# A change to a kernel

A Trainium2 kernel in raw Bass. Each change is traced through the code before it is run; then its result is given, and at the end why.

## The inputs

From the reference program:

~~~python
D_MODEL = 1024
BATCH = 1
SEQ = 256
DEPTH = 2
HEAD_DIM = 64
DIL_PATTERNS = ((128, 1), (512, 4), (2048, 16))
DIL_HEADS_PER_GROUP = 4
DIL_HEADS = len(DIL_PATTERNS) * DIL_HEADS_PER_GROUP
DIL_QBLOCK = 64
NA_HEADS = 8
GRID_W = 64
NA_ROWS_MAX = 8
NA_COLS = 16
NA_QCOLS = 16
D_FF = 2816
ROPE_THETA = 10000.0
RMS_EPS = 1e-6
NEG_INF = -1e30
DIL_QKV = 3 * DIL_HEADS * HEAD_DIM
NA_QKV = 3 * NA_HEADS * HEAD_DIM
IN_WIDTH = DIL_QKV + NA_QKV + 2 * D_MODEL
kernel_name = 'hybrid_dilated_neighbourhood_macaron'
_drawn_inputs = setup_inputs
def setup_inputs(seed: int = 0) -> dict:
    key = jax.random.key(seed)
    ks = jax.random.split(key, 14)
    f32 = jnp.float32
    def normal(k, shape, scale):
        return jax.random.normal(k, shape, f32) * scale
    def gain(k, shape):
        return 1.0 + 0.05 * jax.random.normal(k, shape, f32)
    return {
        'x': normal(ks[0], (BATCH, SEQ, D_MODEL), 1.0),
        'ffn1_norm': gain(ks[1], (DEPTH, D_MODEL)),
        'ffn1_w_up': normal(ks[2], (DEPTH, D_MODEL, 2 * D_FF), D_MODEL ** -0.5),
        'ffn1_w_down': normal(ks[3], (DEPTH, D_FF, D_MODEL), D_FF ** -0.5),
        'mix_norm': gain(ks[4], (DEPTH, D_MODEL)),
        'w_in': normal(ks[5], (DEPTH, D_MODEL, IN_WIDTH), D_MODEL ** -0.5),
        'na_rel_bias': normal(ks[6], (DEPTH, NA_HEADS, 2 * NA_ROWS_MAX - 1, 2 * NA_COLS - 1), 0.1),
        'w_branch_a': normal(ks[7], (DEPTH, DIL_HEADS_PER_GROUP * HEAD_DIM, D_MODEL), (DIL_HEADS_PER_GROUP * HEAD_DIM) ** -0.5),
        'w_branch_b': normal(ks[8], (DEPTH, NA_HEADS * HEAD_DIM, D_MODEL), (NA_HEADS * HEAD_DIM) ** -0.5),
        'w_out': normal(ks[9], (DEPTH, D_MODEL, D_MODEL), D_MODEL ** -0.5),
        'ffn2_norm': gain(ks[10], (DEPTH, D_MODEL)),
        'ffn2_w_up': normal(ks[11], (DEPTH, D_MODEL, 2 * D_FF), D_MODEL ** -0.5),
        'ffn2_w_down': normal(ks[12], (DEPTH, D_FF, D_MODEL), D_FF ** -0.5),
        'final_norm': gain(ks[13], (D_MODEL,)),
    }
def setup_inputs(seed=0):
    import zlib
    import numpy as np
    out = dict(_drawn_inputs(seed))
    spreads = {}
    factors = {'mix_norm': 3.63, 'na_rel_bias': 3.984}
    for name, (base, spread) in spreads.items():
        noise = np.random.default_rng([zlib.crc32(name.encode()), seed]).standard_normal(out[name].shape)
        drawn = base * np.exp(spread * noise) if base else spread * noise
        out[name] = jnp.asarray(drawn.astype(out[name].dtype))
    for name, factor in factors.items():
        out[name] = (out[name] * factor).astype(out[name].dtype)
    return out
~~~

## The kernel

This version passes the check below. Parts that the changes do not touch are left out, as marked.

~~~python
from contextlib import ExitStack
import concourse.bass as bass
import numpy as np
from concourse import mybir
ALU = mybir.AluOpType
ACT = mybir.ActivationFunctionType
F32 = mybir.dt.float32
F32R = mybir.dt.float32r
BF16 = mybir.dt.bfloat16
P = 128
SEQ = 256
TT = SEQ // P
D = 1024
KT = D // P
DEPTH = 2
D_FF = 2816
HD = 64
HALF = HD // 2
DIL_PATTERNS = ((128, 1), (512, 4), (2048, 16))
GROUPS = len(DIL_PATTERNS)
GROUP_HEADS = 4
DIL_HEADS = GROUPS * GROUP_HEADS
NA_HEADS = 8
HEADS = DIL_HEADS + NA_HEADS
GRID_W = 64
NA_COLS = 16
REL_ROWS, REL_COLS = 15, 31
DIL_W = DIL_HEADS * HD
STRIDE = DIL_PATTERNS[1][1]
RUN = SEQ // STRIDE
assert all(d % STRIDE == 0 for _, d in DIL_PATTERNS[1:]) and P % RUN == 0
NA_W = NA_HEADS * HD
NA_AT = 3 * DIL_W
GATE_AT = NA_AT + 3 * NA_W
EPS = 1e-6
NEG_INF = -1e30
NB = 512
GAP = 1920
UNIT = 2048
RING = 3
FC = 256
CHUNKS = D_FF // FC
F_UNITS = 3 * CHUNKS
M_UNITS = 30
L_UNITS = 2 * F_UNITS + M_UNITS
F1_AT, M_AT, F2_AT = 0, F_UNITS, F_UNITS + M_UNITS
assert F_UNITS % RING == 0 and M_UNITS % RING == 0
PHASES = 3
PAIRS = HEADS // 2
DIL_PAIRS = DIL_HEADS // 2
NA_BLOCKS = GRID_W // NA_COLS
NA_KCOLS = 2 * NA_COLS
ROWS_N = SEQ // GRID_W
NA_KEYS = ROWS_N * NA_KCOLS
NA_Q = SEQ // NA_BLOCKS
QUARTER = P // 4
REL_SPAN = 2 * ROWS_N - 1
STRIP = (REL_SPAN - 1) * REL_COLS + NA_KCOLS + NA_COLS
NA_KINDS = 3
KIND = (0, 1, 1, 2)
assert NA_COLS * NA_HEADS == P and NA_KEYS == P and 2 * NA_Q == P and NA_BLOCKS == 2 * TT
V_AT, VC_AT, NQ_AT, G_AT, BA_AT, BB_AT, O_AT = 6, 8, 9, 15, 23, 24, 26
PROJ_CHUNKS = 12
QK_CHUNKS = (0, 1, 2, 5, 6)
Y_AT = 22
C_MASK = 0
C_BLOCK = C_MASK + TT * SEQ
C_NAMASK = C_BLOCK + (GROUPS - 1) * P
C_COS = C_NAMASK + GRID_W
C_SIN = C_COS + TT * HALF
C_IDENT = C_SIN + TT * HALF
C_ALL = C_IDENT + P
def chunk_steps(i):
    if i < 4:
        return (2 * i, 2 * i + 1)
    if i == 4:
        return (VC_AT,)
    return (NQ_AT + 2 * (i - 5), NQ_AT + 2 * (i - 5) + 1)
def step_chunk(m):
    for i in range(PROJ_CHUNKS):
        if m in chunk_steps(i):
            return i, chunk_steps(i).index(m)
    return None, 0
SCORES_AT = {9: (0,), 10: (1,), 11: (2, 3), 13: (4, 5), 16: (6, 7), 18: (8, 9)}
TURN_AT = {10: 0, 11: 1, 12: 2, 14: 4, 17: 6, 19: 8}
TURN_MID = {12: 3, 14: 5, 17: 7, 19: 9}
VALUES_AT = {12: (1,), 13: (2, 3), 16: (4, 5), 18: (6, 7), 20: (8, 9)}
VALUES_MID = {10: (0,)}
MIX_AT = 19
def first_of(p):
    return p if p < 2 else p // 2 * 2
def end_of(p):
    return p + 1 if p < 2 else p // 2 * 2 + 2
def build(nc, x_in, gains, w_up, w_down, w_in, rel_bias, w_a, w_b, w_out, consts, out):
    bias_rows = nc.dram_tensor("bias_rows", [DEPTH, P, NA_HEADS, TT, NA_KEYS], F32, kind="Internal").ap()
    bias_strips = nc.dram_tensor("bias_strips", [DEPTH, P, STRIP], F32, kind="Internal").ap()
    bias_kinds = nc.dram_tensor("bias_kinds", [P, NA_KINDS, DEPTH, REL_SPAN * NA_KCOLS], F32, kind="Internal").ap()
    v_rows = nc.dram_tensor("v_rows", [DEPTH, SEQ, NA_W], F32, kind="Internal").ap()
    with ExitStack() as ctx:
        def sb(name, shape, dt=F32):
            return ctx.enter_context(nc.sbuf_tensor(name, shape, dt))
        def sem(name):
            return ctx.enter_context(nc.semaphore(name))
        sb("gap", [P, GAP // 4])
        raw = [sb(f"raw{i}", [P, UNIT]) for i in range(RING)]
        w_hi = [sb(f"w_hi{i}", [P, UNIT], F32R) for i in range(RING)]
# ... lines 107 to 138 left out
        gainT = sb("gainT", [P, DEPTH * PHASES * KT])
        na_mask = sb("na_mask", [P, NA_KINDS, NA_KCOLS])
        a_hi = a_both[:, :, 0, :]
        a_lo = a_both[:, :, 1, :]
# ... lines 143 to 146 left out
        flat_probs = probs[:, :, :, :].rearrange("p a t k -> p (a t k)")
        def blocks(flat, i):
            return flat[:, i * NB:(i + 1) * NB].rearrange("p (b s) -> p b s", b=2)
        u_low, u_sum, tanh_u, v_low = (blocks(flat_gates, 4 + i) for i in range(4))
# ... lines 151 to 165 left out
        banks = [ctx.enter_context(nc.psum_tensor(f"banks{i}", [P, 2, NB], F32)) for i in range(4)]
        bank = [banks[i // 2][:, i % 2, :] for i in range(8)]
        U_BANKS, V_BANKS = banks[0], banks[1]
        TR = (2, 3, 4, 6)
        ROWS = 7
        ACC = ((4, 5), (6, 7))
        PROJ = ((0, 1), (4, 5))
        SC = (6, 7)
        PT, OB = 2, 3
        YT = (6, 7, 2)
        BANK_A = ((0, 1), (6, 7))
        BANK_B = ((4, 2), (5, 3))
        MT = (0, 1)
# ... lines 179 to 182 left out
        gain_loaded = sem("gain_loaded")
        gain_rows_loaded = sem("gain_rows_loaded")
        gain_turned = sem("gain_turned")
        gainT_ready = sem("gainT_ready")
        bias_spread = [sem(f"bias_spread{l}") for l in range(DEPTH)]
        strips_written = sem("strips_written")
        na_mask_loaded = sem("na_mask_loaded")
        kinds_loaded = sem("kinds_loaded")
        kinds_masked = sem("kinds_masked")
        kinds_written = sem("kinds_written")
        v_written = sem("v_written")
        v_near_loaded = sem("v_near_loaded")
        bias_loaded = sem("bias_loaded")
        raw_arrived = [sem(f"raw_arrived{i}") for i in range(RING)]
        hi_done = sem("hi_done")
        first_arrived = sem("first_arrived")
        part_arrived = [sem(f"part_arrived{h}") for h in range(4)]
        part_hi = sem("part_hi")
        part_lo = sem("part_lo")
        lo_done = sem("lo_done")
        split_free = sem("split_free")
        x_updated = sem("x_updated")
        xg_ready = sem("xg_ready")
        xT_done = sem("xT_done")
        xT_hi = sem("xT_hi")
        xT_lo = sem("xT_lo")
        squares_done = sem("squares_done")
        pool_chain = sem("pool_chain")
        end_mean = sem("end_mean")
        numbers_set = sem("numbers_set")
        rstd_ready = sem("rstd_ready")
        rows_turned = sem("rows_turned")
        rows_ready = sem("rows_ready")
        u_low_done = sem("u_low_done")
        u_read = sem("u_read")
        u_scaled = sem("u_scaled")
        tanh_done = sem("tanh_done")
# ... lines 220 to 262 left out
        GROUP4 = ((0, 0), (1, 0), (0, 1), (1, 1))
        GROUP_END = ((0, 0), (0, 1), (1, 0), (1, 1))
        LAST = DEPTH * PHASES
        def groups(ph):
            return GROUP_END if ph == LAST else GROUP4
        def residues(rows):
            return rows.rearrange("(j r) d -> r j d", r=STRIDE)
        def stream_part(tile, r):
            at = r * RUN % P
            return tile[at:at + RUN, r * RUN // P, :]
        def yT_parts(yT, j):
            src = bank[YT[j]][:, :].rearrange("p (f s) -> p f s", f=2)
            if j == 0:
                return [(yT[:, 0:2, :], src)]
            return [(by_residue(yT[:, 2 * j + f, :]), by_block(src[:, f, :])) for f in range(2)]
        def keys(h):
            return SEQ if h < GROUP_HEADS else P
        def head_part(flat, h, t):
            at = h % 4 * SEQ + t * P
            return flat[:, at:at + P]
        def score_at(h, t):
            return t * SEQ if h < GROUP_HEADS else h // 2 % 2 * SEQ + t * P
        def probs_part(h, t):
            return probs[:, h % 2, t, :] if h < GROUP_HEADS else head_part(flat_probs, h, t)
        def product_at(h, t):
            return ((h // 2 % 2 if h >= GROUP_HEADS else 0) * 2 * TT + h % 2 * TT + t) * HD
        def turned_bank(h):
            if keys(h) == SEQ:
                return bank[PT + h % 2][:, 0:SEQ * TT]
            return bank[PT][:, h % 2 * SEQ:(h % 2 + 1) * SEQ]
        def first_key_col(c):
            return min(max(c * NA_COLS - NA_COLS // 2, 0), GRID_W - NA_KCOLS)
        def by_block(flat):
            return flat.rearrange("p (c g s) -> p g c s", c=NA_BLOCKS, s=NA_COLS // STRIDE)
        def by_residue(flat):
            return flat.rearrange("p (g c s) -> p g c s", c=NA_BLOCKS, s=NA_COLS // STRIDE)
        def unit_used(eng, l, at, u, c=None):
            n = l * L_UNITS + at + u + 1 + RING
            eng.wait_ge(split_free, n if c is None else n + c * 3)
        def load_x(eng, g):
            t, n = GROUP4[g]
            runs = x[:, t, n * NB:(n + 1) * NB]
            for i in range(P // RUN):
                r = t * (P // RUN) + i
                eng.dma_start(runs[i * RUN:(i + 1) * RUN, :], residues(x_in)[r, :, n * NB:(n + 1) * NB]).then_inc(x_loaded[g], 16)
        def x_ready(eng, ph, g):
            if ph == 0:
                eng.wait_ge(x_loaded[g], 16 * P // RUN)
            else:
                eng.wait_ge(x_updated, (ph - 1) * 4 + g + 1)
# ... lines 313 to 315 left out
            def unit(n, slot, parts):
                sp.wait_ge(lo_done, n + 1)
                for dst, src in parts(raw[slot]):
                    sp.dma_start(dst, src).then_inc(raw_arrived[slot], 16)
            def up_unit(f, l, c, a):
                src = w_up[f].rearrange("l (k p) n -> l p k n", p=P)
                def parts(place):
                    to = place[:, :].rearrange("p (k n) -> p k n", n=FC)
                    for h in range(2):
                        cols = src[:, :, 4 * h:4 * h + 4, a * D_FF:(a + 1) * D_FF]
                        yield to[:, 4 * h:4 * h + 4, :], cols[l, :, :, bass.ts(c, FC)]
                return parts
            def rows_unit(w, l, k0):
                src = w.rearrange("l (k p) n -> l p k n", p=P)
                def parts(place):
                    for j in range(2):
                        yield place[:, j * D:(j + 1) * D], src[l, :, k0 + j, :]
                return parts
            def down_unit(f, l, c):
                rows = w_down[f].rearrange("l (k p) n -> l k p n", p=P)
                def parts(place):
                    for j in range(2):
                        yield place[:, j * D:(j + 1) * D], rows[l, c * 2 + j, :, :]
                return parts
            def cols_unit(l, c0, a):
                src = w_in.rearrange("l (k p) n -> l p k n", p=P)
                def parts(place):
                    to = place[:, :].rearrange("p (k n) -> p k n", n=NB)
                    for j in range(2):
                        k = 4 * a + 2 * j
                        yield to[:, 2 * j:2 * j + 2, :], src[l, :, k:k + 2, c0:c0 + NB]
                return parts
            def qk_unit(l, g, a):
                src = w_in.rearrange("l (k p) n -> l p k n", p=P)
                w = GROUP_HEADS * HD
                def parts(place):
                    to = place[:, :].rearrange("p (k n) -> p k n", n=NB)
                    for j in range(2):
                        c0 = j * DIL_W + g * w
                        yield to[:, :, j * w:(j + 1) * w], src[l, :, 4 * a:4 * a + 4, c0:c0 + w]
                return parts
            def last_v_unit(l):
                src = w_in.rearrange("l (k p) n -> l p k n", p=P)
                c0 = 2 * DIL_W + NB
                def parts(place):
                    to = place[:, :].rearrange("p (k n) -> p k n", n=DIL_W - NB)
                    for j in range(2):
                        yield to[:, 4 * j:4 * j + 4, :], src[l, :, 4 * j:4 * j + 4, c0:NA_AT]
                return parts
            def first_part(a, h):
                src = w_up[0].rearrange("l (k p) n -> l p k n", p=P)
                to = raw[a][:, :].rearrange("p (k n) -> p k n", n=FC)
                for k in (4 * h, 4 * h + 2):
                    arrived = first_arrived if (a, k) == (0, 0) else part_arrived[2 * a + h]
                    sp.dma_start(to[:, k:k + 2, :], src[0, :, k:k + 2, a * D_FF:a * D_FF + FC]).then_inc(arrived, 16)
            def feed_forward(f, l, at):
                n0 = l * L_UNITS + at
                if n0 > 0:
                    unit(n0, 0, up_unit(f, l, 0, 0))
                    unit(n0 + 1, 1, up_unit(f, l, 0, 1))
                with sp.Fori(1, CHUNKS) as c:
                    unit(n0 + c * 3 - 1, 2, up_unit(f, l, c, 0))
                    unit(n0 + c * 3, 0, up_unit(f, l, c, 1))
                    unit(n0 + c * 3 + 1, 1, down_unit(f, l, c - 1))
                unit(n0 + F_UNITS - 1, 2, down_unit(f, l, CHUNKS - 1))
# ... lines 381 to 425 left out
        def _(pool):
            for tile, number in ((minus_half, -0.5), (eps4, 4 * EPS)):
                pool.memset(tile, number).then_inc(numbers_set, 1)
            def norm_factors(ph):
                pool.wait_ge(squares_done, ph * 4 + 4)
                pool.tensor_tensor(mean_sq4, half_sums[:, 0, :], half_sums[:, 1, :], ALU.add).then_inc(pool_chain, 1)
                pool.wait_ge(pool_chain, ph * 4 + 1)
                pool.tensor_tensor(mean_sq4, mean_sq4, eps4, ALU.add).then_inc(pool_chain, 1)
                pool.wait_ge(pool_chain, ph * 4 + 2)
                pool.tensor_tensor(half_rstd, mean_sq4, minus_half, ALU.pow).then_inc(pool_chain, 1)
                pool.wait_ge(pool_chain, ph * 4 + 3)
                pool.tensor_tensor(rstd, half_rstd, half_rstd, ALU.add).then_inc(pool_chain, 1)
                pool.wait_ge(pool_chain, ph * 4 + 4)
                pool.tensor_tensor(half_rstd2, rstd, half_rstd, ALU.mult).then_inc(rstd_ready, 1)
            pool.wait_ge(numbers_set, 2)
            norm_factors(0)
# ... lines 442 to 461 left out
            for i in range(NA_KINDS):
                part = kinds[:, i, :, :, :].rearrange("p l d k -> p (l d) k")
                more = na_mask[:, i, :].unsqueeze(1).to_broadcast([P, DEPTH * REL_SPAN, NA_KCOLS])
                pool.tensor_tensor(part, part, more, ALU.add).then_inc(kinds_masked, 1)
            pool.wait_ge(kinds_masked, NA_KINDS)
            pool.dma_start(bias_kinds.rearrange("p i l y -> p (i l y)"),
# ... lines 468 to 482 left out
            for l in range(DEPTH):
# ... lines 484 to 494 left out
                wts = mix_d[:, :, :].rearrange("p g j -> p (g j)").unsqueeze(2).to_broadcast([P, DIL_HEADS * TT, HD])
                pool.tensor_tensor(oh, oh, wts, ALU.mult).then_inc(mix_part, 1)
                pool.wait_ge(mix_part, l * 2 + 1)
                og = [o_dil[:, g * GROUP_HEADS:(g + 1) * GROUP_HEADS, :, :] for g in range(GROUPS)]
# ... lines 499 to 509 left out
        def _(act):
# ... lines 511 to 514 left out
            def hi(l, at, u, c=None):
                slot = (at + u) % RING
                n = l * L_UNITS + at + u
                turn = l * (L_UNITS // RING) + (at + u) // RING + 1
                if c is not None:
                    n = n + c * 3
                    turn = turn + c
                act.wait_ge(raw_arrived[slot], (turn if slot == 2 else turn - 1) * 32)
                act.wait_ge(split_free, n + 1)
                act.activation(w_hi[slot][:, :], raw[slot][:, :], ACT.Copy).then_inc(hi_done, 1)
            def transposed_hi(ph, g):
                t, n = GROUP4[g]
                act.wait_ge(xT_done, ph * 4 + g + 1)
                for j in range(4):
                    k = 4 * n + j
                    upper = act.activation(a_hi[:, k, t * P:(t + 1) * P], bank[TR[g]][:, j * P:(j + 1) * P], ACT.Copy,
                                           scale=gainT[:, ph * KT + k:ph * KT + k + 1])
                upper.then_inc(xT_hi, 1)
            def sum_squares(ph, g):
                t, n = groups(ph)[g]
                x_ready(act, ph, g)
                if g >= 2:
                    act.wait_ge(squares_done, ph * 4 + g - 1)
                act.activation(squares[:, g % 2 * NB:(g % 2 + 1) * NB], x[:, t, n * NB:(n + 1) * NB], ACT.Square,
                               scale=(1 if ph == LAST else 2) * D ** -0.5,
                               accum_out=half_sums[:, n, t:t + 1]).then_inc(squares_done, 1)
# ... lines 541 to 557 left out
            def next_hi(l, f, at):
                if f == 0 or l < DEPTH - 1:
                    hi(l, at, F_UNITS)
            def feed_forward(l, f, at):
# ... lines 562 to 567 left out
                def u_lower(c):
                    if isinstance(c, int) and c == 0:
                        unit_used(act, l, at, 0)
                    else:
                        unit_used(act, l, at, -1, c)
                    act.activation(u_low, U_BANKS[:, :, SEQ:2 * SEQ], ACT.Copy).then_inc(u_low_done, 1)
                def v_lower(c):
                    if isinstance(c, int) and c == 0:
                        unit_used(act, l, at, 1)
                    else:
                        unit_used(act, l, at, 0, c)
                    act.activation(v_low, V_BANKS[:, :, SEQ:2 * SEQ], ACT.Copy).then_inc(v_low_done, 1)
                def tanh(c):
                    act.wait_ge(u_scaled, ff * CHUNKS + c + 1)
                    act.activation(tanh_u, u_sum, ACT.Tanh).then_inc(tanh_done, 1)
                def hT_upper(c, dst):
                    act.wait_ge(hT_done, ff * CHUNKS + c + 1)
                    act.activation(dst, hT, ACT.Copy).then_inc(hT_hi_done, 1)
                u_lower(0)
                hi(l, at, 3)
                v_lower(0)
                act.wait_ge(rows_turned, ff + 1)
                act.activation(half_rstd_rows, bank[ROWS][:, 0:SEQ], ACT.Copy).then_inc(rows_ready, 1)
                hi(l, at, 4)
                tanh(0)
# ... lines 593 to 607 left out
            def mixer(l):
                ph = l * PHASES + 1
                input_begin(l, ph, M_AT)
                for m in range(M_UNITS):
# ... lines 612 to 616 left out
                    if i is not None and chunk_steps(i)[-1] == m - 1:
# ... lines 618 to 621 left out
                        for t in range(TT):
# ... lines 623 to 627 left out
                            if i >= 8:
                                g0 = (i - 8) * NB
                                act.activation(gates[:, t, g0:g0 + NB], src[:, :], ACT.Tanh,
                                               scale=half_rstd[:, t:t + 1]).then_inc(gates_done, 1)
                                continue
                            w = NB
# ... lines 634 to 637 left out
                            else:
                                dst = qk_raw[:, t, :]
                            act.activation(dst, src[:, 0:w], ACT.Copy, scale=rstd[:, t:t + 1]).then_inc(proj_read, 1)
                    for p in SCORES_AT.get(m, ()):
                        for hh in range(2):
# ... lines 643 to 649 left out
                    for j, i in enumerate(QK_CHUNKS):
                        if m == chunk_steps(i)[-1] + 2:
                            act.wait_ge(qkT_done, l * 5 + j + 1)
                            for s in range(2):
# ... lines 654 to 660 left out
                                if i == 5:
# ... lines 662 to 664 left out
                                    turned.then_inc(qkT_read, 1)
                                    continue
                                act.activation(dst, ft, ACT.Copy, scale=HD ** -0.5 if is_q else 1.0).then_inc(qkT_read, 1)
                    if m == MIX_AT:
                        act.wait_ge(mix_exp_in, l + 1)
                        act.activation(mix_e[:, :, :], mix_d[:, :, :], ACT.Exp).then_inc(mix_exp, 1)
                    if m == Y_AT:
                        for j in range(3):
                            act.wait_ge(yT_done, l * 3 + j + 1)
                            for dst, src in yT_parts(yT_hi, j):
                                half = act.activation(dst, src, ACT.Copy)
                            half.then_inc(yT_hi_done, 1)
                    if m == O_AT - 1:
                        for g, (t, n) in enumerate(GROUP4):
                            act.wait_ge(mT_done, l * 4 + g + 1)
                            act.activation(a_hi[:, 4 * n:4 * n + 4, t * P:(t + 1) * P],
                                           bank[MT[g % 2]][:, :].rearrange("p (k s) -> p k s", k=4),
                                           ACT.Copy).then_inc(mT_hi, 1)
            def first_quarter_hi(q):
                act.wait_ge((first_arrived, part_arrived[0])[q], 16)
                part = slice(q * NB, (q + 1) * NB)
                act.activation(w_hi[0][:, part], raw[0][:, part], ACT.Copy).then_inc(part_hi, 1)
            def first_hi(a, h):
                act.wait_ge(part_arrived[2 * a + h], 32)
                half = act.activation(w_hi[a][:, h * D:(h + 1) * D], raw[a][:, h * D:(h + 1) * D], ACT.Copy)
                half.then_inc(part_hi if h == 0 else hi_done, 1)
            act.wait_ge(warm_set, 1)
            act.activation(credits[:, 2 * RING:2 * RING + 1], warm[:, 0:1], ACT.Copy)
            act.wait_ge(gainT_ready, 1)
            transposed_hi(0, 0)
            transposed_hi(0, 1)
            first_quarter_hi(0)
            first_quarter_hi(1)
            first_hi(1, 0)
            sum_squares(0, 0)
            transposed_hi(0, 2)
            sum_squares(0, 1)
            first_hi(0, 1)
            transposed_hi(0, 3)
            first_hi(1, 1)
            sum_squares(0, 2)
            sum_squares(0, 3)
            act.dma_start(cst[:, 0:C_IDENT], consts[:, 0:C_IDENT]).then_inc(consts_loaded, 16)
            for l in range(DEPTH):
                feed_forward(l, 0, F1_AT)
                mixer(l)
                feed_forward(l, 1, F2_AT)
            for t in range(TT):
                for n in range(2):
                    sum_squares(LAST, 2 * t + n)
                act.wait_ge(rstd_ready, LAST + t + 1)
                act.wait_ge(xg_ready, 2 * t + 1)
                act.activation(xg[:, t, 0:NB], xg[:, t, 0:NB], ACT.Copy, scale=rstd[:, t:t + 1]).then_inc(left_ready, 1)
                act.wait_ge(left_ready, t + 1)
                act.wait_ge(result_ready, t + 1)
                r = t * P // RUN + 1
                act.dma_start(residues(out)[r, :, :], stream_part(xg, r)).then_inc(out_written, 16)
            act.wait_ge(out_written, 16 * STRIDE)
        @block.vector
        def _(dve):
# ... lines 725 to 727 left out
            def lo(l, at, u, c=None):
                slot = (at + u) % RING
                n = l * L_UNITS + at + u
                if c is not None:
                    n = n + c * 3
                dve.wait_ge(hi_done, n + 1)
                dve.tensor_tensor(w_lo[slot][:, :], raw[slot][:, :], w_hi[slot][:, :].bitcast(F32),
                                  ALU.subtract).then_inc(lo_done, 1)
            def update(l, ph, end, g):
                t, n = groups(ph)[g]
                if g < 3:
                    dve.wait_ge(acc_done, (ph - 1) * 3 + g + 1)
                else:
                    unit_used(dve, l, end, -1)
                part = x[:, t, n * NB:(n + 1) * NB]
                factor = 0.5 if (ph - 1) % PHASES == 1 else half_rstd[:, t:t + 1]
                dve.scalar_tensor_tensor(part, bank[ACC[t][n]][:, :], factor, part, ALU.mult, ALU.add).then_inc(x_updated, 1)
            def scaled(g):
                t, n = groups(LAST)[g]
                dve.wait_ge(x_updated, (LAST - 1) * 4 + g + 1)
                dve.tensor_tensor(xg[:, t, n * NB:(n + 1) * NB], x[:, t, n * NB:(n + 1) * NB],
                                  gain[:, n * NB:(n + 1) * NB], ALU.mult).then_inc(xg_ready, 1)
            def transposed_lo(ph, g):
                t, n = GROUP4[g]
                dve.wait_ge(xT_hi, ph * 4 + g + 1)
                for j in range(4):
                    k = 4 * n + j
                    lower = dve.scalar_tensor_tensor(a_lo[:, k, t * P:(t + 1) * P], bank[TR[g]][:, j * P:(j + 1) * P],
                                                     gainT[:, ph * KT + k:ph * KT + k + 1],
                                                     a_hi[:, k, t * P:(t + 1) * P].bitcast(F32), ALU.mult, ALU.subtract)
                lower.then_inc(xT_lo, 1)
            def input_groups(l, ph, at):
                update(l, ph, at, 0)
                update(l, ph, at, 1)
                transposed_lo(ph, 0)
                transposed_lo(ph, 1)
                update(l, ph, at, 2)
                update(l, ph, at, 3)
                lo(l, at, 1)
                transposed_lo(ph, 2)
                if at == M_AT:
                    lo(l, at, 2)
                transposed_lo(ph, 3)
            def end_groups(l):
                dve.wait_ge(gain_loaded, 16)
                for t in range(TT):
# ... lines 774 to 782 left out
                    dve.tensor_scalar(xg[:, t, NB:2 * NB], xg[:, t, NB:2 * NB], rstd[:, t:t + 1], None,
                                      ALU.mult).then_inc(result_ready, 1)
            def next_lo(l, f, at):
                if f == 0 or l < DEPTH - 1:
                    lo(l, at, F_UNITS)
            def feed_forward(l, f, at):
# ... lines 789 to 792 left out
                def u_add(c):
                    dve.wait_ge(u_low_done, ff * CHUNKS + c + 1)
                    dve.tensor_tensor(u_sum, U_BANKS[:, :, 0:SEQ], u_low, ALU.add).then_inc(u_read, 1)
                def u_scale(c):
                    dve.wait_ge(u_read, ff * CHUNKS + c + 1)
                    dve.tensor_tensor(u_sum, u_sum, half_rstd_rows.unsqueeze(1).to_broadcast([P, 2, SEQ]),
                                      ALU.mult).then_inc(u_scaled, 1)
                def gate(c):
                    dve.wait_ge(tanh_done, ff * CHUNKS + c + 1)
                    dve.scalar_tensor_tensor(tanh_u, tanh_u, 1.0, u_sum, ALU.add, ALU.mult).then_inc(gated_done, 1)
                def v_add(c):
                    dve.wait_ge(v_low_done, ff * CHUNKS + c + 1)
                    dve.tensor_tensor(v_low, V_BANKS[:, :, 0:SEQ], v_low, ALU.add).then_inc(v_read, 1)
                def product(c):
                    dve.wait_ge(v_read, ff * CHUNKS + c + 1)
                    dve.wait_ge(gated_done, ff * CHUNKS + c + 1)
                    dve.tensor_tensor(hT, tanh_u, v_low, ALU.mult).then_inc(hT_done, 1)
                def hT_lower(c, dst, upper):
                    dve.wait_ge(hT_hi_done, ff * CHUNKS + c + 1)
                    dve.tensor_tensor(dst, hT, upper.bitcast(F32), ALU.subtract).then_inc(hT_lo_done, 1)
                lo(l, at, 2)
                u_add(0)
# ... lines 815 to 840 left out
            def rope(l, i):
# ... lines 842 to 848 left out
                for j, (half, turn) in enumerate(((0, c), (1, s), (1, c), (0, s))):
                    dve.tensor_tensor(rope_tmp[:, j], heads[:, :, :, half, :], turn, ALU.mult).then_inc(rope_part, 1)
                for half, op in ((0, ALU.subtract), (1, ALU.add)):
                    dve.wait_ge(rope_part, l * 12 + 4 * i + 2 * half + 2)
# ... lines 853 to 868 left out
            def masked(l, h):
# ... lines 870 to 892 left out
                dve.wait_ge(scores_read, l * HEADS + h + 1)
                dve.tensor_scalar(neg_top[:, h, :], top[:, h, :], -1.0, None, ALU.mult).then_inc(neg_top_done, 1)
            def products_read(l, p):
                at = product_at(2 * p, 0)
# ... lines 897 to 908 left out
                dve.tensor_tensor(dst, src, rden[:, :, :].unsqueeze(3).to_broadcast([P, 2, TT, HD]),
                                  ALU.mult).then_inc(o_read, 1)
            def mix_weights(l):
                n = [0]
                tops = top[:, 0:DIL_HEADS, :].rearrange("p (g h) t -> p g (h t)", g=GROUPS)
                dens = den[:, 0:DIL_HEADS, :].rearrange("p (g h) t -> p g (h t)", g=GROUPS)
                def chained(ins):
                    ins.then_inc(mix_chain, 1)
                    n[0] += 1
                    dve.wait_ge(mix_chain, l * 6 + n[0])
# ... lines 919 to 921 left out
                dve.tensor_tensor(mix_d[:, :, :], tops, peak.unsqueeze(1).to_broadcast([P, GROUPS, GROUP_HEADS * TT]),
                                  ALU.subtract).then_inc(mix_exp_in, 1)
                dve.wait_ge(mix_exp, l + 1)
                chained(dve.tensor_tensor(mix_d[:, :, :], mix_e[:, :, :], dens, ALU.mult))
# ... lines 926 to 928 left out
                dve.tensor_tensor(mix_d[:, :, :], mix_e[:, :, :],
                                  mix[:, 4, :].unsqueeze(1).to_broadcast([P, GROUPS, GROUP_HEADS * TT]),
                                  ALU.mult).then_inc(mix_ready, 1)
            def merge(l):
                dve.wait_ge(a_read, l * 4 + 4)
                for g, (t, n) in enumerate(GROUP4):
# ... lines 935 to 940 left out
                    dve.scalar_tensor_tensor(from_b, gates[:, t, D + n * NB:D + (n + 1) * NB], 1.0,
                                             bank[BANK_B[t][n]][:, :], ALU.add, ALU.mult).then_inc(b_read, 1)
                    if g >= 2:
                        merged_lo(l, g - 2)
                    dve.wait_ge(b_read, l * 4 + g + 1)
                    part = merged[:, t, n * NB:(n + 1) * NB]
                    dve.tensor_tensor(part, part, from_b, ALU.add).then_inc(merged_done, 1)
            def mixer(l):
                ph = l * PHASES + 1
                input_groups(l, ph, M_AT)
                dve.wait_ge(consts_loaded, 16)
                for m in range(M_UNITS):
# ... lines 953 to 980 left out
                                half = dve.tensor_tensor(dst, src, upper.bitcast(F32), ALU.subtract)
                            half.then_inc(yT_lo_done, 1)
                    if m == BA_AT:
                        dve.wait_ge(gates_done, l * 8 + 8)
                        for g, (t, n) in enumerate(GROUP4):
                            if g < 3:
                                dve.wait_ge(a_done, l * 3 + g + 1)
                            else:
                                unit_used(dve, l, M_AT, BA_AT)
                            dve.scalar_tensor_tensor(merged[:, t, n * NB:(n + 1) * NB], gates[:, t, n * NB:(n + 1) * NB], 1.0,
                                                     bank[BANK_A[t][n]][:, :], ALU.add, ALU.mult).then_inc(a_read, 1)
            def merged_lo(l, g):
                t, n = GROUP4[g]
                dve.wait_ge(mT_hi, l * 4 + g + 1)
                dve.tensor_tensor(a_lo[:, 4 * n:4 * n + 4, t * P:(t + 1) * P],
                                  bank[MT[g % 2]][:, :].rearrange("p (k s) -> p k s", k=4),
                                  a_hi[:, 4 * n:4 * n + 4, t * P:(t + 1) * P].bitcast(F32),
                                  ALU.subtract).then_inc(mT_lo, 1)
            def first_quarter_lo(q):
                dve.wait_ge(part_hi, q + 1)
                part = slice(q * NB, (q + 1) * NB)
                dve.tensor_tensor(w_lo[0][:, part], raw[0][:, part], w_hi[0][:, part].bitcast(F32),
                                  ALU.subtract).then_inc(part_lo, 1)
            def first_lo(a, h):
                part = slice(h * D, (h + 1) * D)
                if h == 0:
                    dve.wait_ge(part_hi, 3)
                else:
                    dve.wait_ge(hi_done, a + 1)
                half = dve.tensor_tensor(w_lo[a][:, part], raw[a][:, part], w_hi[a][:, part].bitcast(F32), ALU.subtract)
                half.then_inc(part_lo if h == 0 else lo_done, 1)
            dve.wait_ge(gain_turned, 1)
            dve.tensor_copy(gainT[:, :], bank[5][:, 0:LAST * KT]).then_inc(gainT_ready, 1)
            dve.wait_ge(gainT_ready, 1)
            transposed_lo(0, 0)
            transposed_lo(0, 1)
            first_quarter_lo(0)
            first_quarter_lo(1)
            first_lo(1, 0)
            transposed_lo(0, 2)
            first_lo(0, 1)
            transposed_lo(0, 3)
            first_lo(1, 1)
            for l in range(DEPTH):
                feed_forward(l, 0, F1_AT)
                mixer(l)
                feed_forward(l, 1, F2_AT)
            end_groups(DEPTH - 1)
        @block.tensor
        def _(pe):
            def product(dst, s_hi, s_lo, m_hi, m_lo, start, stop):
                pe.matmul(dst, s_hi, m_hi, start=start, stop=False)
                pe.matmul(dst, s_hi, m_lo, start=False, stop=False)
                return pe.matmul(dst, s_lo, m_hi, start=False, stop=stop)
            def split_ready(l, at, u, c=None):
                n = l * L_UNITS + at + u
                if c is not None:
                    n = n + c * 3
                pe.wait_ge(lo_done, n + 1 + RING)
            def cols(slot, t, a, dst, start, stop, js=range(4), nk=4):
                w = UNIT // nk
                for j in js:
                    k = nk * a + j
                    mm = product(dst[:, 0:w], a_hi[:, k, t * P:(t + 1) * P], a_lo[:, k, t * P:(t + 1) * P],
                                 w_hi[slot][:, j * w:(j + 1) * w], w_lo[slot][:, j * w:(j + 1) * w],
                                 start and j == 0, stop and j == nk - 1)
                return mm
            def rows(slot, s_hi, s_lo, k0, t, n, dst, start, stop):
                for j in range(2):
                    at = j * D + n * NB
                    mm = product(dst[:, :], s_hi[:, k0 + j, t * P:(t + 1) * P], s_lo[:, k0 + j, t * P:(t + 1) * P],
                                 w_hi[slot][:, at:at + NB], w_lo[slot][:, at:at + NB], start and j == 0, stop and j == 1)
                return mm
            def spin(n):
                for _ in range(n):
                    pe.matmul(bank[7][:, :], warm[:, 0:P], warm[:, :], start=True, stop=True)
            def input_transposes(ph, g):
                t, n = GROUP4[g]
                x_ready(pe, ph, g)
                for j in range(4):
                    c = n * NB + j * P
                    tr = pe.transpose(bank[TR[g]][:, j * P:(j + 1) * P], x[:, t, c:c + P], ident)
                tr.then_inc(xT_done, 1)
            def input_products(l, ph, at, part):
                for a in range(2):
                    split_ready(l, at, a)
                    for t in range(TT):
                        pe.wait_ge(xT_lo, ph * 4 + 2 * a + t + 1)
                        part(a, t, (0, 1))
                        if a == 0:
                            input_transposes(ph, t + 2)
                        part(a, t, (2, 3))
            def up(slot, pair, ks, between=None, blocks=(0, 1)):
                for b in blocks:
                    if b == 1 and between is not None:
                        between()
                    for k in ks:
                        at = k * FC + b * P
                        w = w_hi[slot][:, at:at + P]
                        both = a_both[:, k, :, :].rearrange("p h s -> p (h s)")
                        if k == 0:
                            mm = pe.matmul(pair[:, b, :], w, both, start=True, stop=False)
                        mm = pe.matmul(pair[:, b, 0:SEQ], w_lo[slot][:, at:at + P], a_hi[:, k, :], start=False, stop=False)
                        if k > 0:
                            mm = pe.matmul(pair[:, b, :], w, both, start=False, stop=k == KT - 1)
                return mm
            FIRST, SECOND = range(0, KT // 2), range(KT // 2, KT)
            def turn_rows(l, ph):
                pe.wait_ge(rstd_ready, ph + 1)
                for t in range(TT):
                    tr = pe.transpose(bank[ROWS][:, t * P:(t + 1) * P], half_rstd[:, t:t + 1].to_broadcast([P, P]), ident)
                tr.then_inc(rows_turned, 1)
            def first_products(l, ph, at):
                if ph == 0:
                    for g in range(1, 3):
                        input_transposes(0, g)
                        spin(5)
                    pe.wait_ge(xT_lo, 2)
                    for b in range(2):
                        for q in range(2):
                            pe.wait_ge(part_lo, q + 1)
                            up(0, U_BANKS, (2 * q, 2 * q + 1), blocks=(b,))
                    input_transposes(0, 3)
                    pe.wait_ge(part_lo, 3)
                else:
                    split_ready(l, at, 0)
                    pe.wait_ge(xT_lo, ph * 4 + 2)
                    up(0, U_BANKS, FIRST, lambda: input_transposes(ph, 2))
                    input_transposes(ph, 3)
                    split_ready(l, at, 1)
                up(1, V_BANKS, FIRST)
                split_ready(l, at, 0)
                pe.wait_ge(xT_lo, ph * 4 + 4)
                up(0, U_BANKS, SECOND).then_inc(split_free, 1)
                if ph > 0:
                    turn_rows(l, ph)
                split_ready(l, at, 1)
                up(1, V_BANKS, SECOND).then_inc(split_free, 1)
                if ph == 0:
                    turn_rows(l, ph)
            def feed_forward(l, f, at):
# ... lines 1122 to 1124 left out
                def down(c, slot, s_hi, s_lo, start):
                    pe.wait_ge(hT_lo_done, done + c + 1)
                    for g, (t, n) in enumerate(GROUP4):
                        mm = rows(slot, s_hi, s_lo, 0, t, n, bank[ACC[t][n]], start, False)
                    mm.then_inc(split_free, 1)
                def up_pair(c):
                    split_ready(l, at, -1, c)
                    pe.wait_ge(u_read, done + c)
                    up(2, U_BANKS, range(KT)).then_inc(split_free, 1)
                    split_ready(l, at, 0, c)
                    pe.wait_ge(v_read, done + c)
                    up(0, V_BANKS, range(KT)).then_inc(split_free, 1)
                first_products(l, ph, at)
                def chunk(c, first):
                    up_pair(c)
                    split_ready(l, at, 1, c)
                    down(c - 1, 1, hT_hi, hT_lo, first)
# ... lines 1142 to 1146 left out
                def group(slot, s_hi, s_lo, g, stop):
                    t, n = order[g]
                    return rows(slot, s_hi, s_lo, 0, t, n, bank[ACC[t][n]], False, stop)
# ... lines 1150 to 1162 left out
            def next_transposes(ph, g):
                if ph < LAST:
                    input_transposes(ph, g)
            def qk_transposes(l, j, i):
                if i < GROUPS:
                    pe.wait_ge(rope_done, (l * GROUPS + i + 1) * 2)
                    src = qk_rot
                else:
                    pe.wait_ge(proj_read, l * 16 + 2 * i + 2)
                    src = qk_raw
                for f in range(4):
                    for t in range(TT):
                        at = (f % 2) * SEQ + t * P
                        tr = pe.transpose(bank[PROJ[i % 2][f // 2]][:, at:at + P], src[:, t, f * P:(f + 1) * P], ident)
                tr.then_inc(qkT_done, 1)
# ... lines 1178 to 1200 left out
            def turn_probs(l, h):
                pe.wait_ge(exp_done, l * HEADS + h + 1)
                if h >= 2:
                    pe.wait_ge(probsT_read, l * HEADS + h // 2 * 2)
                if h == 3:
                    pe.wait_ge(o_read, l * PAIRS + 1)
                for k in range(keys(h) // P):
                    for t in range(TT):
                        part = probs_part(h, t)[:, k * P:(k + 1) * P]
                        tr = pe.transpose(turned_bank(h)[:, k * SEQ + t * P:k * SEQ + (t + 1) * P], part, ident)
                tr.then_inc(probsT_done, 1)
# ... lines 1212 to 1245 left out
                def first_chunk(a, t, js):
                    mm = cols((M_AT + a) % RING, t, a, bank[PROJ[0][t]], a == 0, a == 1, js)
                    if js[-1] < 3:
                        return
                    if t == 1:
                        mm.then_inc(split_free, 1)
                    elif a == 1:
                        mm.then_inc(proj_done, 1)
                def merged_transposes(g):
                    t, n = GROUP4[g]
                    pe.wait_ge(merged_done, l * 4 + g + 1)
                    if g >= 2:
                        pe.wait_ge(mT_lo, l * 4 + g - 1)
                    for j in range(4):
                        c = n * NB + j * P
                        tr = pe.transpose(bank[MT[g % 2]][:, j * P:(j + 1) * P], merged[:, t, c:c + P], ident)
                    tr.then_inc(mT_done, 1)
# ... lines 1263 to 1339 left out
                def group(j, g, start, stop):
                    t, n = GROUP4[g]
                    return rows((M_AT + O_AT + j) % RING, a_hi, a_lo, 2 * j, t, n, bank[ACC[t][n]], start, stop)
# ... lines 1343 to 1375 left out
_INS = ["ffn1_w_up", "ffn1_w_down", "ffn2_w_up", "ffn2_w_down", "w_in", "na_rel_bias", "w_branch_a", "w_branch_b", "w_out"]
# ... lines 1377 to 1397 left out
    parts.append(np.eye(P, dtype=np.float32))
    return np.concatenate(parts, axis=1)
def kernel(**inputs):
# ... lines 1401 to 1408 left out
    ap = {name: nc.dram_tensor(f"{name}_dram", a.shape, F32, kind="ExternalInput").ap() for name, a in arrays.items()}
    out = nc.dram_tensor("out_dram", (SEQ, D), F32, kind="ExternalOutput").ap()
# ... lines 1411 to 1415 left out
~~~

## The check

Each version is built for the chip and then run in the instruction-level simulator with its race detector on. The run must end, and the outputs must be finite and agree with the reference within bounds. A version can fail by a data race, a semaphore race, a deadlock, NaN or inf, wrong values, a read of memory that it has not written, or a refusal by the build. The simulator fills memory that was never written with NaN and refuses most reads of bytes that still belong to an earlier tile.

## Change 1, to the kernel above

~~~diff
--- before.py
+++ after.py
@@ -198,6 +198,9 @@
         first_arrived = sem("first_arrived")
         part_arrived = [sem(f"part_arrived{h}") for h in range(4)]
         part_hi = sem("part_hi")
+        quarter_hi = sem("quarter_hi")
+        pair_hi = sem("pair_hi")
+        pair_lo = sem("pair_lo")
         part_lo = sem("part_lo")
         lo_done = sem("lo_done")
         split_free = sem("split_free")
@@ -680,10 +683,17 @@
                             act.activation(a_hi[:, 4 * n:4 * n + 4, t * P:(t + 1) * P],
                                            bank[MT[g % 2]][:, :].rearrange("p (k s) -> p k s", k=4),
                                            ACT.Copy).then_inc(mT_hi, 1)
-            def first_quarter_hi(q):
-                act.wait_ge((first_arrived, part_arrived[0])[q], 16)
-                part = slice(q * NB, (q + 1) * NB)
-                act.activation(w_hi[0][:, part], raw[0][:, part], ACT.Copy).then_inc(part_hi, 1)
+            def second_quarter_hi():
+                act.wait_ge(part_arrived[0], 16)
+                act.activation(w_hi[0][:, NB:2 * NB], raw[0][:, NB:2 * NB], ACT.Copy).then_inc(part_hi, 1)
+            def pair_of_two_hi(g, h):
+                t, n = GROUP4[g]
+                act.wait_ge(xT_done, g + 1)
+                for j in (2 * h, 2 * h + 1):
+                    k = 4 * n + j
+                    upper = act.activation(a_hi[:, k, t * P:(t + 1) * P], bank[TR[g]][:, j * P:(j + 1) * P], ACT.Copy,
+                                           scale=gainT[:, k:k + 1])
+                upper.then_inc(pair_hi if h == 0 else xT_hi, 1)
             def first_hi(a, h):
                 act.wait_ge(part_arrived[2 * a + h], 32)
                 half = act.activation(w_hi[a][:, h * D:(h + 1) * D], raw[a][:, h * D:(h + 1) * D], ACT.Copy)
@@ -691,17 +701,17 @@
             act.wait_ge(warm_set, 1)
             act.activation(credits[:, 2 * RING:2 * RING + 1], warm[:, 0:1], ACT.Copy)
             act.wait_ge(gainT_ready, 1)
-            transposed_hi(0, 0)
-            transposed_hi(0, 1)
-            first_quarter_hi(0)
-            first_quarter_hi(1)
+            for g in range(2):
+                pair_of_two_hi(g, 0)
+                pair_of_two_hi(g, 1)
+            second_quarter_hi()
+            sum_squares(0, 0)
             first_hi(1, 0)
-            sum_squares(0, 0)
             transposed_hi(0, 2)
-            sum_squares(0, 1)
             first_hi(0, 1)
             transposed_hi(0, 3)
             first_hi(1, 1)
+            sum_squares(0, 1)
             sum_squares(0, 2)
             sum_squares(0, 3)
             act.dma_start(cst[:, 0:C_IDENT], consts[:, 0:C_IDENT]).then_inc(consts_loaded, 16)
@@ -996,15 +1006,27 @@
                                   bank[MT[g % 2]][:, :].rearrange("p (k s) -> p k s", k=4),
                                   a_hi[:, 4 * n:4 * n + 4, t * P:(t + 1) * P].bitcast(F32),
                                   ALU.subtract).then_inc(mT_lo, 1)
+            def first_quarter_hi():
+                dve.wait_ge(first_arrived, 16)
+                dve.tensor_copy(w_hi[0][:, 0:NB], raw[0][:, 0:NB]).then_inc(quarter_hi, 1)
+            def pair_of_two_lo(g, h):
+                t, n = GROUP4[g]
+                dve.wait_ge(pair_hi if h == 0 else xT_hi, g + 1)
+                for j in (2 * h, 2 * h + 1):
+                    k = 4 * n + j
+                    lower = dve.scalar_tensor_tensor(a_lo[:, k, t * P:(t + 1) * P], bank[TR[g]][:, j * P:(j + 1) * P],
+                                                     gainT[:, k:k + 1], a_hi[:, k, t * P:(t + 1) * P].bitcast(F32),
+                                                     ALU.mult, ALU.subtract)
+                lower.then_inc(pair_lo if h == 0 else xT_lo, 1)
             def first_quarter_lo(q):
-                dve.wait_ge(part_hi, q + 1)
+                dve.wait_ge((quarter_hi, part_hi)[q], 1)
                 part = slice(q * NB, (q + 1) * NB)
                 dve.tensor_tensor(w_lo[0][:, part], raw[0][:, part], w_hi[0][:, part].bitcast(F32),
                                   ALU.subtract).then_inc(part_lo, 1)
             def first_lo(a, h):
                 part = slice(h * D, (h + 1) * D)
                 if h == 0:
-                    dve.wait_ge(part_hi, 3)
+                    dve.wait_ge(part_hi, 2)
                 else:
                     dve.wait_ge(hi_done, a + 1)
                 half = dve.tensor_tensor(w_lo[a][:, part], raw[a][:, part], w_hi[a][:, part].bitcast(F32), ALU.subtract)
@@ -1012,10 +1034,13 @@
             dve.wait_ge(gain_turned, 1)
             dve.tensor_copy(gainT[:, :], bank[5][:, 0:LAST * KT]).then_inc(gainT_ready, 1)
             dve.wait_ge(gainT_ready, 1)
-            transposed_lo(0, 0)
-            transposed_lo(0, 1)
+            pair_of_two_lo(0, 0)
+            first_quarter_hi()
             first_quarter_lo(0)
+            pair_of_two_lo(1, 0)
             first_quarter_lo(1)
+            pair_of_two_lo(0, 1)
+            pair_of_two_lo(1, 1)
             first_lo(1, 0)
             transposed_lo(0, 2)
             first_lo(0, 1)
@@ -1092,14 +1117,15 @@
                 tr.then_inc(rows_turned, 1)
             def first_products(l, ph, at):
                 if ph == 0:
-                    for g in range(1, 3):
-                        input_transposes(0, g)
-                        spin(5)
+                    input_transposes(0, 1)
+                    spin(7)
+                    pe.wait_ge(pair_lo, 2)
+                    pe.wait_ge(part_lo, 1)
+                    up(0, U_BANKS, (0, 1))
+                    input_transposes(0, 2)
                     pe.wait_ge(xT_lo, 2)
-                    for b in range(2):
-                        for q in range(2):
-                            pe.wait_ge(part_lo, q + 1)
-                            up(0, U_BANKS, (2 * q, 2 * q + 1), blocks=(b,))
+                    pe.wait_ge(part_lo, 2)
+                    up(0, U_BANKS, (2, 3))
                     input_transposes(0, 3)
                     pe.wait_ge(part_lo, 3)
                 else:
~~~

### Trace

1. The hunks, in order.
- Hunk 1 adds the semaphores `quarter_hi`, `pair_hi`, `pair_lo`.
- Hunk 2 (ScalarE): `first_quarter_hi(q)` becomes `second_quarter_hi` (`w_hi[0][:, 512:1024]`, `part_hi`). The new `pair_of_two_hi(g, h)` reads `bank[TR[g]]`, writes `a_hi`, and raises `pair_hi` or `xT_hi`.
- Hunk 3 reorders the ScalarE prologue, including `sum_squares(0, 0)` and `sum_squares(0, 1)`.
- Hunk 4 (VectorE): the new `first_quarter_hi` writes `w_hi[0][:, 0:512]`. The new `pair_of_two_lo` reads `bank[TR[g]]` and writes `a_lo`. The waits on `part_hi` change.
- Hunk 5 reorders the VectorE prologue.
- Hunk 6 (TensorE, `ph == 0`): new order of transposes, `spin(7)` and `up` calls, with a wait on `pair_lo`.

2. ScalarE, by hand. `TR = (2, 3, 4, 6)` and `GROUP4[0] = (0, 0)`, `GROUP4[1] = (1, 0)`.
- (0,0): waits `xT_done >= 1`, reads bank 2 columns 0:128 and 128:256, k = 0, 1; `pair_hi` becomes 1.
- (0,1): the same wait, already met; reads bank 2 columns 256:384 and 384:512, k = 2, 3; `xT_hi` becomes 1.
- (1,0): waits `xT_done >= 2`, reads bank 3 columns 0:256; `pair_hi` becomes 2.
- (1,1): reads bank 3 columns 256:512; `xT_hi` becomes 2.
`transposed_hi(0, 2)` and `(0, 3)` then bring `xT_hi` to 3 and 4, so later waits `ph * 4 + g + 1` keep their meaning.

3. VectorE, by hand. `pair_of_two_lo(0, 0)` has one wait, `dve.wait_ge(pair_hi if h == 0 else xT_hi, g + 1)`, here `pair_hi >= 1`. It then reads `bank[2][:, 0:128]` and `bank[2][:, 128:256]` on all 128 partitions. The `a_hi` bytes it reads (k = 0, 1, t = 0) were written by the two activations before the increment on the same strict-FIFO queue, so the SBUF side has the order it had before.

4. Can ScalarE and VectorE be in bank 2 together? Before the change, `transposed_lo(0, 0)` waited for `xT_hi >= 1`, which sat on the last of four ScalarE reads of bank 2; ScalarE had left the bank. Now the increment of `pair_hi` sits on the second read. ScalarE goes straight on to `pair_of_two_hi(0, 1)`, whose only wait is `act.wait_ge(xT_done, g + 1)`, and reads bank 2 columns 256:512. It waits on neither `pair_lo` nor any other VectorE semaphore. VectorE, released by `pair_hi`, reads columns 0:256 of the same bank and does not wait for `xT_hi >= 1`. `bank[2]` is `banks[1][:, 0, :]`, 512 fp32 values, one 2 KiB bank, and both operands span all four quadrants. The Trainium skill, "PSUM — Partial Sum Buffer", states that two different engines on one bank and quadrant at once raise a collision, a ScalarE read against a VectorE read included, and at disjoint columns too. No semaphore separates these two pairs of reads, and both start from the same event. This is a PSUM bank conflict.

5. The same question for bank 3. `pair_of_two_lo(1, 0)` waits `pair_hi >= 2` and reads bank 3 columns 0:256, while `pair_of_two_hi(1, 1)` reads columns 256:512. The VectorE waits since `pair_of_two_lo(0, 0)` (`first_arrived`, `quarter_hi`) involve no ScalarE instruction. The overlap in time depends on when the weights arrive, but the accesses are unordered all the same: a second conflict. The `h == 1` halves wait on `xT_hi`, raised by ScalarE's last read of that bank, and are ordered.

6. The new copy on VectorE. `first_part` raises `first_arrived` for `(a, k) == (0, 0)`, which fills `to[:, 0:2, :]`, columns 0:512 of `raw[0]` with `FC = 256`. One DMA, wait 16: complete. `tensor_copy` writes `w_hi[0][:, 0:NB]`, SBUF to SBUF, fp32 into `F32R`. VectorE already writes `w_lo` and `a_lo`, whose declarations are among the lines left out. Whether the build accepts a VectorE copy into float32r, or rounds it as ScalarE does, the Trainium skill does not say; no finding rests on it. The read-after-write on VectorE itself is closed by `dve.wait_ge((quarter_hi, part_hi)[q], 1)` with q = 0.

7. Counts on `part_hi`. `part_arrived[0]` gets only the k = 2 DMA, so 16 is right for `second_quarter_hi`, which makes `part_hi` 1. `first_hi(1, 0)` makes it 2. `first_quarter_lo(1)` waits for 1 and `first_lo(1, 0)` waits for 2. Both increments come from ScalarE in queue order, so each value names one writer. `part_lo` is 1, 2, 3 after quarter 0, quarter 1 and `first_lo(1, 0)`, all from VectorE.

8. TensorE operands. `up(0, U_BANKS, (0, 1))` reads `a_both[:, k]` for k = 0, 1 over both t, covered by `pair_lo >= 2` (groups 0 and 1, h = 0, each behind `pair_hi`). It reads weight columns `k * FC + b * P`, 0 to 512, covered by `part_lo >= 1`, which follows `quarter_hi`. `up(0, U_BANKS, (2, 3))` needs k = 2, 3, covered by `xT_lo >= 2`, and columns 512:1024, covered by `part_lo >= 2`. `xT_lo` still ends the phase at 4.

9. Accumulation. `U_BANKS = banks[0]`: b = 0 is bank 0, b = 1 is bank 1. Each gets one `start=True` matmul at k = 0 over all 512 columns. The transposes between the calls write banks 4 and 6, so they do not clear the bits of banks 0 and 1; the sums stand.

10. TensorE against readers. `V_BANKS = banks[1]` is banks 2 and 3. `up(1, V_BANKS, FIRST)` comes after `xT_lo >= 2`; VectorE's four pair reads precede that increment on its queue, and its wait `xT_hi >= 2` covers ScalarE's reads. `input_transposes(0, 2)` now writes bank 4 later than before, and readers still wait on `xT_done >= 3`. `spin` writes bank 7 only. The first transpose `input_transposes(0, 0)` is in lines left out.

11. Can the waits form a cycle? `pair_lo >= 2` needs `pair_hi >= 2`, which needs `xT_done >= 2`, issued before TensorE's wait. `first_quarter_lo(1)` needs `second_quarter_hi`, which needs only a DMA. `transposed_hi(0, 2)` needs `input_transposes(0, 2)`, which follows `pair_lo >= 2` and `part_lo >= 1`. `input_transposes(0, 3)` follows `xT_lo >= 2` and `part_lo >= 2`, none of which need `xT_done >= 3`. Every chain ends at a DMA or an earlier transpose.

12. `sum_squares`. The order 0, 1, 2, 3 is kept, so `squares_done` counts as before, and g = 2 still waits for 1 before reusing its half of `squares`.

13. Weighing. Counts, operands and accumulation hold, and no cycle appears. The unordered ScalarE and VectorE reads of bank 2 (step 4) are present on every schedule and are met at the very start; bank 3 (step 5) follows. A refusal of the float32r copy is possible but has no support in the printed lines. The remaining doubt is whether the detector reports read against read on one bank. The forecast is a PSUM bank conflict on bank 2 between `pair_of_two_hi(0, 1)` and `pair_of_two_lo(0, 0)`.

Verdict before the run: it fails with a data race (chance of passing: 14 in 100).

### Result

The version failed with a data race.

~~~text
PsumBankConflict: PSUM bank conflict (core 0): DVE READ(banks1) and the earlier Activation READ(banks1) both use PSUM bank 2, partitions 0-31, and nothing orders them: the earlier instruction is Activation instruction #9 and engine DVE is only synchronized with Activation instructions through #7.
Prior Instruction I-724 : ACT Activation out=[dt.float32r@a_both_set+1536:[[4096, 128], [1, 128]]] in=[dt.float32@banks1_set+384:[[1024, 128], [1, 128]], 0, dt.float32@gainT_set+3:[[48, 128], [1, 1]], 0] func=ActivationFunctionType.Copy  update:S[xT_hi]++1
Current Instruction I-2174 : DVE TensorScalarPtr wait:S[pair_hi]>=1 out=[dt.float32r@a_both_set+256:[[4096, 128], [1, 128]]] in=[dt.float32@banks1_set:[[1024, 128], [1, 128]], dt.float32@gainT_set:[[48, 128], [1, 1]], dt.float32@a_both_set:[[4096, 128], [1, 128]]] op0=AluOpType.mult reverse0=False op1=AluOpType.subtract reverse1=False apply_transpose=False is_tensor_scalar_addr=False is_scalar_tensor_tensor=True is_tensor_tensor_scan=False negate_second_output=False 
~~~

## Trying a fix

Step 4 found it: I-724, the ScalarE read at `banks1_set+384` that raises `xT_hi`, is `pair_of_two_hi(0, 1)`; I-2174, released by `pair_hi` >= 1, is `pair_of_two_lo(0, 0)`. Step 5 names the bank 3 twin. ScalarE's second half needs VectorE's `pair_lo` first.

~~~diff
--- before.py
+++ after.py
@@ -690,4 +690,6 @@
                 t, n = GROUP4[g]
                 act.wait_ge(xT_done, g + 1)
+                if h == 1:
+                    act.wait_ge(pair_lo, g + 1)
                 for j in (2 * h, 2 * h + 1):
                     k = 4 * n + j
~~~

VectorE raises `pair_lo` to 1 and 2 after its first-half reads of banks 2 and 3, so each second ScalarE half starts after them. `pair_lo` >= g + 1 needs only `pair_hi` >= g + 1, raised earlier by ScalarE, and a weight DMA, so no cycle forms. A second fault may remain: the VectorE copy into float32r, or the moved `sum_squares` meeting an alias in left-out lines. Passing is likely. Chance of passing: 82 in 100.

The patched version passed the check.

The run passed, which confirms the added wait on bank 2 and shows no cycle; the patched version was not run on a chip. It cures the fault, and bank 3 gets the same wait. Given up is the overlap of ScalarE's second half with VectorE's first half on one bank.

## Why change 1 failed

Accesses by two engines to one PSUM bank and quadrant must be ordered, reads against reads and disjoint columns included; the Trainium skill, "PSUM — Partial Sum Buffer", gives the rule. Before the change, `transposed_hi` raised `xT_hi` on its last read, and `transposed_lo` waited for it.

By that page a chip would be harmed where the reads overlap: a collision error, status 1004, and mostly wrong data for the readers (not run on a chip).

The trace in hindsight. Step 4 decided it, and the message names the pair forecast in step 13.

The result settles both doubts of step 13. The detector reports read against read on one bank. The build accepts VectorE's `tensor_copy` into `w_hi[0]`, which the patched version keeps; its rounding on a chip is not run.

The failing run stopped before it could show the bank 3 conflict of step 5, and the patched version orders those reads too. Step 6 was loose in one detail: `a_lo = a_both[:, :, 1, :]` is printed, and it is the declaration of `a_both` that is left out, which the message shows as float32r; the declaration of `w_lo` is not printed. Step 11 was loose too: `second_quarter_hi` follows `pair_of_two_hi(1, 1)` on ScalarE's queue, so it needs `xT_done` >= 2 as well as its DMA; TensorE issues those transposes before its wait on `pair_lo`, so no cycle follows.

To carry over. When one engine's accesses to a PSUM bank are split so that another engine can start early, check that the second engine's wait covers the first engine's last access to that bank and quadrant, or that the first engine waits for the second before it goes back there. Disjoint columns and read-only access do not make the overlap safe.
